# Hybrid model: gated mixing, attention, feed-forward, convolution, top-k indexed attention

A Trainium2 kernel in raw Bass, and a series of changes to it. Each change is traced through the code, then its result is given.

The kernel is written as five instruction streams, one for each engine, and every order between them is an explicit semaphore wait. The sync engine streams weights into an eight-slot `ring` and, for the two feed-forward passes, into a two-way `fring`; the scalar engine loads the input, the constants and the parameter rows, which the tensor engine turns into columns. The tensor engine writes products into the eight banks `pb`, and the vector and scalar engines evacuate them, doing norms, softmax, gating and convolution. Each feed-forward pass runs eleven steps and also accumulates the modulation vector from `f_ada`. Two final layers score positions with index heads, pick the top 64 by repeated `v.max` and `v.match_replace`, and attend under that mask.

## The inputs

The reference program's inputs, by name, type and shape:

~~~text
x: float32 [1, 256, 1024]
a_norm: float32 [1, 1024]
a_w_in: float32 [1, 1024, 3080]
a_b_gates: float32 [1, 2, 4]
a_h_norm: float32 [1, 1024]
a_w_out: float32 [1, 1024, 1024]
kv_norm: float32 [1024]
w_kv: float32 [1024, 2048]
k_norm: float32 [128]
b_norm: float32 [1, 1024]
b_w_q: float32 [1, 1024, 1024]
b_q_norm: float32 [1, 128]
b_w_o: float32 [1, 1024, 1024]
f_norm: float32 [2, 1024]
f_w_up: float32 [2, 1024, 5632]
f_conv_w: float32 [2, 3, 5632]
f_conv_b: float32 [2, 5632]
f_w_down: float32 [2, 2816, 1024]
c_2: float32 [1, 1024]
w_ada_2: float32 [2, 1024, 3072]
b_ada_2: float32 [2, 3072]
g_pre_2: float32 [2, 1024]
w_in_2: float32 [2, 1024, 2504]
conv_w_2: float32 [2, 31, 512]
conv_b_2: float32 [2, 512]
conv_ln_g_2: float32 [2, 512]
conv_ln_b_2: float32 [2, 512]
w_pw2_2: float32 [2, 512, 512]
q_norm_g_2: float32 [2, 256]
w_uq_2: float32 [2, 256, 1024]
w_qidx_2: float32 [2, 256, 512]
kv_norm_g_2: float32 [2, 128]
w_uv_2: float32 [2, 8, 128, 64]
rel_bias_2: float32 [32, 8]
w_out_2: float32 [2, 1024, 1024]
g_post_2: float32 [2, 1024]
~~~

## The kernel

This version passes the check below. Parts that the changes do not touch are left out, as marked.

~~~python
from contextlib import ExitStack
import numpy as np
import concourse.bass as bass
from concourse import mybir
F32 = mybir.dt.float32
ALU = mybir.AluOpType
ACT = mybir.ActivationFunctionType
AX = mybir.AxisListType
P = 128
T = 256
TB = T // P
D = 1024
DC = D // P
EPS = 1e-6
M_HEADS, M_DQK, M_DV = 4, 128, 256
A_HEADS, A_DH = 8, 128
ROT = A_DH // 4
HALF = ROT // 2
D_FF = 2816
FF_STEPS = D_FF // 256
DEPTH = 2
D_CONV, TAPS = 512, 31
CC = D_CONV // P
IDX_HEADS, D_IDX = 8, 64
TOPK = 64
IDX_ORDER = ((0, 2), (1, 3), (4, 6), (5, 7), (0, 2, 4, 6), (1, 3, 5, 7))
BUCKETS, MAX_DISTANCE = 32, 128
NEG = -1e30
CAUSAL = -3.0e38
PICKED = -3.4e38
RING = 8
DIAG = P + T
COLS = {}
_n = 0
for _name, _rows in ([("f_conv_w0", 132), ("f_conv_b0", 44), ("f_conv_w1", 132), ("f_conv_b1", 44),
                      ("a_norm", 8), ("f_norm", 16), ("kv_norm", 8), ("b_norm", 8), ("a_h_norm", 8),
                      ("k_norm", 1), ("b_q_norm", 1), ("c_2", 8), ("b_ada_2", 48), ("g_pre_2", 16),
                      ("conv_w_2", 248), ("conv_b_2", 8), ("conv_ln_g_2", 8), ("conv_ln_b_2", 8),
                      ("q_norm_g_2", 4), ("kv_norm_g_2", 2), ("g_post_2", 16)]):
    COLS[_name] = (_n, _rows)
    _n += _rows
NCOL = -(-_n // P) * P
PIECES = []
for _name, (_at, _rows) in COLS.items():
    _done = 0
    while _done < _rows:
        _m = min(_rows - _done, P - (_at + _done) % P)
        PIECES.append((_name, _done, _at + _done, _m))
        _done += _m
NTURN = NCOL // P
CONST = {}
_n = 0
for _name, _w in (("ident", P), ("flip", P), ("mask_st", T), ("mask_ts", DIAG), ("mask_top", DIAG),
                  ("cos", TB * HALF), ("sin", TB * HALF), ("head_col", 16), ("head_row", 4 * P),
                  ("bucket", 3 * P)):
    CONST[_name] = (_n, _w)
    _n += _w
NCONST = _n
def shape_constants():
    c = np.zeros((P, NCONST), np.float32)
    def put(name, a):
        c[:a.shape[0], CONST[name][0]:CONST[name][0] + a.shape[1]] = a
# ... lines 63 to 91 left out
def model(nc, I, out):
    with ExitStack() as ctx:
        def sb(name, shape):
            return ctx.enter_context(nc.sbuf_tensor(name, shape, F32))
        sems = {}
        def S(name):
            if name not in sems:
                sems[name] = ctx.enter_context(nc.semaphore(name))
            return sems[name]
# ... lines 101 to 117 left out
        pb = [ctx.enter_context(nc.psum_tensor(f"bank{i}", [P, 512], F32)) for i in range(8)]
        def W(a, b):
            return work[:, a:b]
        def pc(name, w, at=0):
            a = CONST[name][0] + at
            return consts[:, a:a + w]
        def col(name, i):
            return cols[:, bass.ds(COLS[name][0] + i, 1)]
        def three(ap, n):
            return ap.rearrange("p (a b) -> p a b", a=n)
# ... lines 128 to 140 left out
        scratch = nc.dram_tensor("bias_rows", (8, 3 * P), F32)
# ... lines 142 to 193 left out
        def cut(w, c, n=256):
            return w.rearrange("(k p) n -> p k n", p=P)[:, :, c:c + n]
        def slot(n):
            return ring[:, n % RING, :]
        def slot8(n):
            return slot(n).rearrange("p (k n) -> p k n", k=8)
        HQ = M_HEADS * M_DQK
# ... lines 201 to 206 left out
        O_VAL, O_GATE, O_GC, O_CQ, O_KV, O_KI, O_WI, O_GA = 0, 512, 1024, 1536, 1792, 1920, 1984, 1992
# ... lines 208 to 219 left out
            loads.append([(slot(n + 11).rearrange("p (k n) -> p k n", k=CC),
                           I["w_pw2_2"][l].rearrange("(k p) n -> p k n", p=P))])
            loads += [[(slot8(n + 12 + i), cut(I["w_out_2"][l], 256 * i))] for i in range(4)]
        landed = [0] * RING
        ring_count = []
        for n, parts in enumerate(loads):
            landed[n % RING] += 16 * len(parts)
            ring_count.append(landed[n % RING])
        def arrived(eng, n):
            eng.wait_ge(S(f"ring{n % RING}"), ring_count[n])
        def product(eng, n):
            eng.wait_ge(S("product"), n + 1)
        block = ctx.enter_context(nc.Block())
        @block.sync
        def _(sp):
            def load(n):
                if n >= RING:
                    product(sp, n - RING)
                for dst, src in loads[n]:
                    sp.dma_start(dst, src).then_inc(S(f"ring{n % RING}"), 16)
            def load_ffn(f, i, par, first):
                up = I["f_w_up"][f].rearrange("(k p) n -> p k n", p=P)
                down = I["f_w_down"][f].rearrange("(k p) n -> p k n", p=P)
                g = FF_STEPS * f + i
                if not first:
                    sp.wait_ge(S("up_done"), g - 1)
                for j, c in enumerate((i * 256, D_FF + i * 256)):
                    sp.dma_start(fring[:, par, j, :].rearrange("p (k n) -> p k n", k=8),
                                 up[:, :, bass.ds(c, 256)]).then_inc(S(f"f_up{par}"), 16)
                if not first:
                    sp.wait_ge(S("down_done"), g - 1)
                sp.dma_start(fring[:, par, 2, :].rearrange("p (k n) -> p k n", k=2),
                             down[:, bass.ds(2 * i, 2), :]).then_inc(S(f"f_down{par}"), 16)
            def load_ada(l, k):
                src = I["w_ada_2"][l].rearrange("(k p) n -> p k n", p=P)
                for half in range(2):
                    sp.wait_ge(S("ada_free"), 2 * (8 * l + k) + half + 1)
                    sp.dma_start(f_ada[:, half, :].unsqueeze(1),
                                 src[:, bass.ds(k, 1), 1536 * half:1536 * half + 1536])\
                        .then_inc(S(f"ada{half}"), 16)
            def ffn_loads(f):
                sp.wait_ge(S("up_done"), FF_STEPS * f + 1)
                with sp.Fori(0, 4) as j:
                    for s in range(2):
                        load_ffn(f, 2 * j + s + 2, (FF_STEPS * f + s) % 2, False)
                        load_ada(f, 2 * j + s)
                load_ffn(f, FF_STEPS - 1, (FF_STEPS * f + FF_STEPS - 1) % 2, False)
            for n in range(RING):
                if n == 2:
                    sp.wait_ge(S("param_in"), 16 * len(PIECES))
                load(n)
            load_ffn(0, 0, 0, True)
            load_ffn(0, 1, 1, True)
            for n in range(8, 24):
                load(n)
            ffn_loads(0)
            load_ffn(1, 0, 1, False)
            load_ffn(1, 1, 0, False)
            for n in range(24, 40):
                load(n)
            ffn_loads(1)
            sp.wait_ge(S("down_done"), 2 * FF_STEPS)
            sp.wait_ge(S("rows_out"), 16)
            sp.dma_start(skew, bass.AP(scratch, 0, [[1, P], [3 * P, 8], [1, T]])).then_inc(S("skew_in"), 16)
            for l in range(DEPTH):
                if l > 0:
                    sp.wait_ge(S("uv_done"), 2 * l)
                w = I["w_in_2"][l].rearrange("(k p) n -> p k n", p=P)
                sp.dma_start(w_widx, w[:, :, O_WI:O_WI + 8]).then_inc(S("small_in"), 16)
                sp.dma_start(w_qidx, I["w_qidx_2"][l].rearrange("(k p) n -> p k n", p=P))\
                    .then_inc(S("small_in"), 16)
                sp.dma_start(w_uv, I["w_uv_2"][l].rearrange("h p n -> p h n")).then_inc(S("small_in"), 16)
                for n in (range(40, 48) if l == 0 else range(48, 64)):
                    load(n)
            sp.wait_ge(S("y_cp"), 4)
            sp.dma_start(out[0].rearrange("(b p) n -> p b n", p=P), y_rows).then_inc(S("stored"), 16)
            sp.wait_ge(S("stored"), 16)
        @block.gpsimd
        def _(pool):
            nc.gpsimd.memset(ones[:, :], 1.0).then_inc(S("ones_set"), 1)
            nc.gpsimd.memset(m_gw[:, :, :], 0.0).then_inc(S("gw_zero"), 1)
            for l in range(DEPTH):
                for h in range(8):
                    n = 8 * l + h
                    pool.wait_ge(S("kmask_done"), l + 1)
                    if h == 0:
                        pool.wait_ge(S("bias_cp"), 8)
                    if n >= 2:
                        pool.wait_ge(S("sc_read"), 8 + n - 1)
                    nc.gpsimd.tensor_tensor(am[h % 2], biasT[:, h, :], kmask, ALU.add)\
                        .then_inc(S("am_done"), 1)
        @block.scalar
        def _(act):
            done = [0]
            def link(ins):
                done[0] = done[0] + 1
                ins.then_inc(S("act_step"), 1)
                return done[0]
            def after(n):
                act.wait_ge(S("act_step"), n)
            def root(nn, src, tmp, dst):
                act.wait_ge(S("ms_done"), nn + 1)
                if nn >= 1:
                    act.wait_ge(S("rstd_done"), nn)
                after(link(nc.scalar.activation(tmp, src, ACT.Ln)))
                nc.scalar.activation(dst, tmp, ACT.Exp, scale=-0.5).then_inc(S("guess_done"), 1)
            def squares(k):
                for half in range(2):
                    act.wait_ge(S("h_ready"), k + 1)
                    nc.scalar.activation(sq[:, 4 * half:4 * half + 4, :], hT[:, 4 * half:4 * half + 4, :],
                                         ACT.Square).then_inc(S("sq_done"), 1)
            act.dma_start(x_rows[:, 0, :], I["x"][0, 0:P, :]).then_inc(S("x_in"), 16)
            act.dma_start(x_rows[:, 1, :], I["x"][0, P:T, :]).then_inc(S("x_in"), 16)
            act.dma_start(consts[:, :], I["consts"]).then_inc(S("const_in"), 16)
            flat = {"f_conv_w0": I["f_conv_w"][0].rearrange("j (c p) -> j c p", p=P),
                    "f_conv_w1": I["f_conv_w"][1].rearrange("j (c p) -> j c p", p=P),
                    "f_conv_b0": I["f_conv_b"][0].rearrange("(c p) -> c p", p=P),
                    "f_conv_b1": I["f_conv_b"][1].rearrange("(c p) -> c p", p=P)}
            for name, first, r, m in PIECES:
                src = I[name] if name in I else flat[name]
                if name in ("kv_norm", "k_norm"):
                    src = src.rearrange("(c p) -> c p", p=P)
                elif name == "conv_w_2":
                    src = src.rearrange("l j (c p) -> (l j c) p", p=P)
                elif name in I:
                    src = src.rearrange("l (c p) -> (l c) p", p=P)
                elif "conv_w" in name:
                    src = src.rearrange("j c p -> (j c) p")
                act.dma_start(pstage[r % P:r % P + m, r // P, :], src[first:first + m, :])\
                    .then_inc(S("param_in"), 16)
            act.wait_ge(S("gw_zero"), 1)
            w = I["a_w_in"][0].rearrange("(k p) n -> p k n", p=P)
            act.dma_start(m_gw[:, :, 0:4], w[:, :, 3072:3076]).then_inc(S("gw_in"), 16)
            act.dma_start(m_gw[:, :, 32:36], w[:, :, 3076:3080]).then_inc(S("gw_in"), 16)
            act.dma_start(sml[0:4, 160:161], I["a_b_gates"][0, 0, :].unsqueeze(1)).then_inc(S("gb_in"), 16)
            act.dma_start(sml[32:36, 160:161], I["a_b_gates"][0, 1, :].unsqueeze(1)).then_inc(S("gb_in"), 16)
            act.dma_start(sml[0:BUCKETS, 161:169], I["rel_bias_2"]).then_inc(S("rb_in"), 16)
            act.dma_start(sml[:, 64:96], I["k_norm"][0:ROT].partition_broadcast(P)).then_inc(S("gbc_in"), 16)
            act.dma_start(sml[:, 96:128], I["b_q_norm"][0, 0:ROT].partition_broadcast(P)).then_inc(S("gbc_in"), 16)
            act.wait_ge(S("params_turned"), 2)
            nc.scalar.activation(cols[:, 0:512], pb[4][:, :], ACT.Copy).then_inc(S("cols_done"), 1)
            nc.scalar.activation(cols[:, 512:NCOL], pb[5][:, 0:NCOL - 512], ACT.Copy)\
# ... lines 362 to 383 left out
            def decay(h):
                act.wait_ge(S("m_tmp"), h + 1)
                if h == 0:
                    act.wait_ge(S("ccol_done"), 1)
                e = m_e[h % 2]
                nc.scalar.activation(e[:, 0:T], e[:, 0:T], ACT.Exp, bias=sml[:, h:h + 1])\
                    .then_inc(S("m_exp"), 1)
                nc.scalar.activation(e[:, T:DIAG], e[:, T:DIAG], ACT.Exp, bias=sml[:, 4 + h:5 + h])\
                    .then_inc(S("m_exp"), 1)
            def numer(h):
                act.wait_ge(S("m_num_done"), h + 1)
                bank = pb[h % 2][:, :].rearrange("p (a b) -> p a b", a=2)
                nc.scalar.activation(m_num[:, 2 * h:2 * h + 2, :], bank, ACT.Copy).then_inc(S("m_num_out"), 1)
                if h >= 2:
                    act.wait_ge(S("m_sqs"), h - 1)
                nc.scalar.activation(m_sqn[:, 2 * (h % 2):2 * (h % 2) + 2, :], bank, ACT.Square)\
                    .then_inc(S("m_num_out"), 1)
# ... lines 401 to 410 left out
            def ffn(f):
                def step(g, i, par):
                    act.wait_ge(S("u_ready"), g + 1)
                    act.wait_ge(S("act_ready"), g)
                    for v in range(2):
                        for c in range(2):
                            n = 22 * v + 2 * i + c
                            nc.scalar.activation(f_t[v][:, c, :], f_u[:, v, c, 0:T], ACT.Identity,
                                                 bias=col(f"f_conv_b{f}", n),
                                                 scale=col(f"f_conv_w{f}", n)).then_inc(S("tap0_done"), 1)
                    act.wait_ge(S("gate_conv"), g + 1)
                    nc.scalar.activation(f_sg.rearrange("p (a b) -> p a b", a=2), f_t[1], ACT.Silu)\
                        .then_inc(S("silu_done"), 1)
                g0 = FF_STEPS * f
                for i in (0, 1):
                    step(g0 + i, i, (g0 + i) % 2)
                with act.Fori(0, 4) as j:
                    for s in range(2):
                        i = 2 * j + s + 2
                        step(g0 + i, i, (g0 + s) % 2)
                step(g0 + FF_STEPS - 1, FF_STEPS - 1, (g0 + FF_STEPS - 1) % 2)
# ... lines 432 to 439 left out
            def rows_out(s):
                product(act, 16 + s)
                dst = (a_kt, a_qt, a_v)[s // 4]
                for b in range(TB):
                    c = 256 * (s % 4)
                    nc.scalar.activation(dst[:, b, c:c + 256], pb[banks[s]][:, 256 * b:256 * b + 256],
                                         ACT.Copy, scale=rcol[:, b:b + 1]).then_inc(S("tok_out"), 1)
# ... lines 447 to 471 left out
            def attention(a, oT):
                for n in range(10):
                    if n < 8:
                        h = 8 * a + n
                        act.wait_ge(S("max_done"), h + 1)
                        for b, (x, y) in enumerate(((0, P), (P, DIAG))):
                            at = 136 + 2 * (n % 2) + b
                            nc.scalar.activation(p_sb[n % 2][:, x:y], sc_sb[n % 2][:, x:y], ACT.Exp,
                                                 bias=sml[:, at:at + 1], accum_out=sml[:, at + 4:at + 5])\
                                .then_inc(S("exp_done"), 1)
                    if 1 <= n < 9:
                        h = 8 * a + n - 1
                        act.wait_ge(S("p_turned"), h + 1)
                        nc.scalar.activation(pt_sb[(n - 1) % 2], pb[2 + (n - 1) % 2][:, 0:DIAG], ACT.Copy)\
                            .then_inc(S("pt_out"), 1)
                    if n >= 2:
                        h = 8 * a + n - 2
                        act.wait_ge(S("o_done"), h + 1)
                        nc.scalar.activation(oT[:, n - 2, :], pb[4 + n % 2][:, 0:T], ACT.Copy)\
                            .then_inc(S("o_out"), 1)
# ... lines 492 to 495 left out
            for m in range(2):
                act.wait_ge(S("bias_turned"), m + 1)
                for half in range(2):
                    src = three(pb[2 * m + half][:, :], 2)
                    dst = biasT[:, 4 * m + 2 * half:4 * m + 2 * half + 2, :]
                    nc.scalar.activation(dst[:, :, 0:P], src[:, :, P:T], ACT.Copy).then_inc(S("bias_cp"), 1)
                    nc.scalar.activation(dst[:, :, P:DIAG], src, ACT.Copy).then_inc(S("bias_cp"), 1)
            def layer(l):
                nn = 7 + 4 * l
# ... lines 505 to 535 left out
                for r in range(6):
                    act.wait_ge(S("idx_done"), 6 * l + r + 1)
                    if r >= 2 or l > 0:
                        act.wait_ge(S("relu_read"), 6 * l + r - 1)
                    nc.scalar.activation(relu[r % 2], pb[(4, 5, 6, 7, 2, 3)[r]][:, :], ACT.Relu)\
                        .then_inc(S("relu_done"), 1)
# ... lines 542 to 548 left out
                for c in range(CC):
# ... lines 550 to 552 left out
                    nc.scalar.activation(b_y[:, c, :], b_a[:, c, 0:T], ACT.Identity,
                                         bias=col("conv_b_2", 4 * l + c),
                                         scale=col("conv_w_2", 124 * l + c)).then_inc(S("conv0_done"), 1)
                act.wait_ge(S("yn_done"), l + 1)
                nc.scalar.activation(sq[:, 0:4, :], b_yn, ACT.Square).then_inc(S("ynsq_done"), 1)
# ... lines 558 to 577 left out
        def _(pe):
            mm = nc.tensor.matmul
            def feat(n, bank, x, w=None, nk=DC, chunks=2, at=0, x_ready=None, last_of_slot=True):
                w = slot8(n) if w is None else w
                arrived(pe, n)
                for c in range(chunks):
                    for k in range(nk):
                        if c == 0 and x_ready is not None:
                            x_ready(k)
                        last = mm(bank[:, T * c:T * (c + 1)], w[:, k, at + P * c:at + P * (c + 1)], x[:, k, :],
                                  start=(k == 0), stop=(k == nk - 1))
                return last.then_inc(S("product"), 1) if last_of_slot else last
            def token(n, bank, x, x_ready=None):
                arrived(pe, n)
                for b in range(TB):
                    for k in range(DC):
                        if b == 0 and x_ready is not None:
                            x_ready(k)
                        last = mm(bank[:, T * b:T * (b + 1)], x[:, k, P * b:P * (b + 1)], slot8(n)[:, k, :],
                                  start=(k == 0), stop=(k == DC - 1))
                last.then_inc(S("product"), 1)
            def ss(n, bank, src=None):
                pe.wait_ge(S("sum_done"), n + 1)
                mm(bank, ones[:, 0:P], sq[:, 0, :] if src is None else src, start=True, stop=True)\
                    .then_inc(S("ss_done"), 1)
            def token_rstd(bank):
                for b in range(TB):
                    last = nc.tensor.transpose(bank[:, P * b:P * (b + 1)], rstd[:, P * b:P * (b + 1)], ident)
                last.then_inc(S("rcol_turned"), 1)
            def xg_ready(base):
                return lambda k: pe.wait_ge(S("xg_ready"), base + k + 1)
            pe.wait_ge(S("const_in"), 16)
            pe.wait_ge(S("x_in"), 32)
            for m in range(4):
                for c in range(2):
                    for b in range(TB):
                        last = nc.tensor.transpose(pb[m][:, T * c + P * b:T * c + P * b + P],
                                                   x_rows[:, b, P * (2 * m + c):P * (2 * m + c + 1)], ident)
                last.then_inc(S("x_turned"), 1)
            pe.wait_ge(S("param_in"), 16 * len(PIECES))
            for bank, r0, r1 in ((pb[4], 0, 4), (pb[5], 4, NTURN)):
                for r in range(r0, r1):
                    last = nc.tensor.transpose(bank[:, P * (r - r0):P * (r - r0 + 1)], pstage[:, r, :], ident)
                last.then_inc(S("params_turned"), 1)
            pe.wait_ge(S("rb_in"), 16)
            mm(pb[6][0:8, 0:3 * P], sml[0:BUCKETS, 161:169], pc("bucket", 3 * P)[0:BUCKETS, :],
               start=True, stop=True).then_inc(S("rowsT_done"), 1)
            pe.wait_ge(S("ones_set"), 1)
            feat(0, pb[0], xg, x_ready=xg_ready(0))
            feat(1, pb[1], xg)
            pe.wait_ge(S("cols_done"), 2)
            ss(0, pb[5][:, 0:T])
# ... lines 630 to 634 left out
            last.then_inc(S("m_gate_proj"), 1)
            pe.wait_ge(S("rstd_done"), 1)
            token_rstd(pb[5])
            pe.wait_ge(S("rows_done"), 1)
# ... lines 639 to 650 left out
            def spread(h, row, sem):
                last = mm(pb[4 + h // 2][:, T * (h % 2):T * (h % 2 + 1)], head_row[:, P * h:P * (h + 1)], row,
                          start=True, stop=True)
                if h % 2:
                    last.then_inc(S(sem), 1)
# ... lines 656 to 669 left out
            def m_square_sum(h):
                pe.wait_ge(S("m_sqs"), h + 1)
                mm(pb[6][0:4, T:2 * T], pc("head_col", 16)[:, 4 * h:4 * h + 4], m_sqn[:, 2 * (h % 2), :],
                   start=False, stop=(h == 3), skip_group_check=True).then_inc(S("m_sums"), 1)
# ... lines 674 to 695 left out
                if h < 2:
                    m_scores(h + 2)
                if h >= 1:
                    m_square_sum(h - 1)
            m_square_sum(3)
            pe.wait_ge(S("rstd_done"), 2)
            for h in range(4):
                spread(h, rows[0:4, 7, :], "f_spread")
            pe.wait_ge(S("m_num_out"), 8)
            for m in range(4):
                feat(12 + m, pb[m], m_y,
                     x_ready=(lambda k: pe.wait_ge(S("m_y_done"), k // 2 + 1)) if m == 0 else None)
            def ffn(f, nth):
                g0 = FF_STEPS * f
                def up(g, par, turn, x_ready=None):
                    if x_ready is None:
                        pe.wait_ge(S("u_ready"), g - 1)
                    pe.wait_ge(S(f"f_up{par}"), 32 * turn)
                    for j in range(2):
                        w = fring[:, par, j, :].rearrange("p (k n) -> p k n", k=8)
                        for c in range(2):
                            for k in range(DC):
                                if x_ready is not None and j == 0 and c == 0:
                                    x_ready(k)
                                last = mm(pb[4 + 2 * par + j][:, T * c:T * (c + 1)], w[:, k, P * c:P * (c + 1)],
                                          xg[:, k, :], start=(k == 0), stop=(k == DC - 1))
                    last.then_inc(S("up_done"), 1)
                def down(g, par, turn, first=False, end=False):
                    pe.wait_ge(S(f"f_down{par}"), 16 * turn)
                    pe.wait_ge(S("act_ready"), g + 1)
                    w = fring[:, par, 2, :].rearrange("p (k n) -> p k n", k=2)
                    for k in range(2):
                        for m in range(DC):
                            last = mm(pb[m // 2][:, T * (m % 2):T * (m % 2 + 1)], w[:, k, P * m:P * (m + 1)],
                                      f_act[:, par, T * k:T * (k + 1)],
                                      start=(first and k == 0 and m % 2 == 0), stop=(end and k == 1),
                                      skip_group_check=True)
                    last.then_inc(S("down_done"), 1)
                p = g0 % 2
                up(g0, p, g0 // 2 + 1, x_ready=xg_ready(8 + 16 * f))
                ss(nth, pb[6 - 2 * p][:, 0:T])
                pe.wait_ge(S("rstd_done"), 3 + 4 * f)
                if f == 0:
                    up(1, 1, 1, x_ready=lambda k: None)
                else:
                    pe.wait_ge(S("u_ready"), g0 - 0)
                    up(g0 + 1, 1 - p, (g0 + 1) // 2 + 1, x_ready=lambda k: None)
                down(g0, p, g0 // 2 + 1, first=True)
                with pe.Fori(0, 4) as j:
                    for s in range(2):
                        g = 2 * j + (g0 + s + 2)
                        up(g, (g0 + s) % 2, j + ((g0 + s) // 2 + 2))
                        down(g - 1, (g0 + s + 1) % 2, j + ((g0 + s - 1) // 2 + 2))
                g = g0 + FF_STEPS - 1
                up(g, g % 2, g // 2 + 1)
                down(g - 1, (g - 1) % 2, (g - 1) // 2 + 1)
                down(g, g % 2, g // 2 + 1, end=True)
                pe.wait_ge(S("u_ready"), g + 1)
                pe.wait_ge(S("ada_free"), 2 + 16 * (f + 1))
                for m in range(6):
                    if m >= 4:
                        pe.wait_ge(S("mod_red"), 6 * f + m - 3)
                    for c in range(4):
                        last = nc.tensor.transpose(pb[4 + m % 4][:, P * c:P * (c + 1)],
                                                   f_acc[:, P * (4 * m + c):P * (4 * m + c + 1)], ident)
                    last.then_inc(S("ada_turned"), 1)
            ffn(0, 1)
            def attention(a, q, k, v, between=None):
                for n in range(10):
                    if n < 8:
                        h = 8 * a + n
                        if n >= 2:
                            pe.wait_ge(S("sc_read"), h - 1)
                        bank = pb[n % 2]
                        mm(bank[:, 0:P], q[:, n, 0:P], k(n)[:, 0:P], start=True, stop=True)
                        mm(bank[:, P:DIAG], q[:, n, P:T], k(n)[:, 0:T], start=True, stop=True)\
                            .then_inc(S("scores_done"), 1)
                    if 1 <= n < 9:
                        h = 8 * a + n - 1
                        pe.wait_ge(S("p_ready"), h + 1)
                        if n >= 3:
                            pe.wait_ge(S("pt_out"), h - 1)
                        bank = pb[2 + (n - 1) % 2]
                        for x in (0, P, 2 * P):
                            last = nc.tensor.transpose(bank[:, x:x + P], p_sb[(n - 1) % 2][:, x:x + P], ident)
                        last.then_inc(S("p_turned"), 1)
                    if n >= 2:
                        h = 8 * a + n - 2
                        pe.wait_ge(S("pt_out"), h + 1)
                        if n >= 4:
                            pe.wait_ge(S("o_out"), h - 1)
                        pt = pt_sb[n % 2]
                        bank = pb[4 + n % 2]
                        mm(bank[:, 0:T], v(0, n - 2), pt[:, 0:T], start=True, stop=False)
                        mm(bank[:, P:T], v(1, n - 2), pt[:, T:DIAG], start=False, stop=True)\
                            .then_inc(S("o_done"), 1)
            pe.wait_ge(S("mod_red"), 6)
            token(16, pb[0], xg, x_ready=xg_ready(16))
            ss(2, pb[7][:, 0:T])
            token(17, pb[1], xg)
            pe.wait_ge(S("rstd_done"), 4)
            token_rstd(pb[7])
            token(18, pb[2], xg)
            token(19, pb[3], xg)
            token(20, pb[4], a_xq, x_ready=lambda k: pe.wait_ge(S("xq_ready"), k + 1))
            token(21, pb[5], a_xq)
            token(22, pb[6], a_xq)
            for s, bank in ((7, 0), (8, 1), (9, 2), (10, 3), (11, 4)):
                pe.wait_ge(S("tok_out"), 2 * (s - 7 if s < 11 else 4) + 2)
                token(16 + s, pb[bank], a_xq if s == 7 else xg)
            for i, src in ((0, a_kt), (1, a_qt)):
# ... lines 807 to 829 left out
            pe.wait_ge(S("h_ready"), 5)
            pe.wait_ge(S("mod_red"), 12)
            skew_f = skew.rearrange("p h t -> p (h t)")
            for m in range(4):
# ... lines 834 to 837 left out
            def layer(l):
# ... lines 839 to 841 left out
                ss(ns, pb[7][:, 0:T])
                feat(n, pb[0], xg, x_ready=lambda k: pe.wait_ge(S("xs_done"), 8 * l + k + 1))
                feat(n + 1, pb[1], xg)
                pe.wait_ge(S("small_in"), 48 * (l + 1))
# ... lines 846 to 864 left out
                pe.wait_ge(S("wcol_done"), l + 1)
                feat(n + 4, pb[2], b_cqn, w=w_qidx, nk=2, at=0, last_of_slot=False).then_inc(S("qi_proj"), 1)
                pe.wait_ge(S("kvt_out"), l + 1)
                feat(n + 4, pb[3], b_cqn, w=w_qidx, nk=2, at=256, last_of_slot=False)\
# ... lines 869 to 905 left out
                for m in range(4):
                    feat(n + 12 + m, pb[m], y2,
                         x_ready=(lambda k: pe.wait_ge(S("y2_attn"), 2 * l + (k - 4) // 2 + 1) if k >= 4 else None)
                         if m == 0 else None)
                ss(ns + 4, pb[4][:, 0:T])
# ... lines 911 to 920 left out
        def _(dve):
            v = nc.vector
            done = [0, 0]
            def link(ins):
                ins.then_inc(S("dve_step"), 1)
                done[1] += 1
                return done[0] + done[1]
            def after(n):
                dve.wait_ge(S("dve_step"), n)
            def then(ins):
                after(link(ins))
            def mean_square(n, bank, dst, size):
                dve.wait_ge(S("ss_done"), n + 1)
                return v.tensor_scalar(dst, bank, 1.0 / size, EPS, ALU.mult, ALU.add)
            def newton(nn, a, y, t):
                dve.wait_ge(S("guess_done"), nn + 1)
                then(v.tensor_tensor(t, y, y, ALU.mult))
                then(v.tensor_tensor(t, t, a, ALU.mult))
                then(v.tensor_scalar(t, t, -0.5, 1.5, ALU.mult, ALU.add))
                v.tensor_tensor(y, y, t, ALU.mult).then_inc(S("rstd_done"), 1)
                dve.wait_ge(S("rstd_done"), nn + 1)
            def fold(x, n, last):
                while n > 2:
                    n //= 2
                    then(v.tensor_tensor(x[:, 0:n, :], x[:, 0:n, :], x[:, n:2 * n, :], ALU.add))
                v.tensor_tensor(x[:, 0, :], x[:, 0, :], x[:, 1, :], ALU.add).then_inc(S(last), 1)
            def gained(k, dst, name, sem, at=0):
                for c in range(DC):
                    v.tensor_scalar(dst[:, c, :], hT[:, c, :], col(name, at + c), None, ALU.mult)\
                        .then_inc(S(sem), 1)
            def residual_norm(n, nn):
                dve.wait_ge(S("sq_done"), 2 * (n if n < 4 else 4 + (n - 4) // 5) + 2)
                fold(sq, DC, "sum_done")
            def add_output(first):
                for m in range(4):
                    product(dve, first + m)
                    x = hT[:, 2 * m:2 * m + 2, :]
                    last = v.tensor_tensor(x, x, three(pb[m][:, :], 2), ALU.add)
                    n = link(last)
                after(n)
# ... lines 961 to 1001 left out
            def m_decay(h):
                dve.wait_ge(S("m_spread"), h // 2 + 1)
                if h >= 2:
                    dve.wait_ge(S("m_p"), h - 1)
                src = pb[4 + h // 2][:, T * (h % 2):T * (h % 2 + 1)]
                e = m_e[h % 2]
                v.tensor_tensor(e[:, 0:T], src, pc("mask_st", T), ALU.add)
                v.tensor_tensor(e[:, T:DIAG], src[:, P:T], pc("mask_st", P), ALU.add).then_inc(S("m_tmp"), 1)
# ... lines 1010 to 1057 left out
            def ffn(f, nth, nn):
# ... lines 1059 to 1066 left out
                def step(g, i, par, ada=None):
# ... lines 1068 to 1073 left out
                    for tap in (1, 2):
                        marks = [] if tap == 1 else marks
                        new = []
                        for q in (1, 0):
                            for c in range(2):
# ... lines 1079 to 1086 left out
                                if tap == 2 and q == 1 and c == 1:
                                    ins.then_inc(S("gate_conv"), 1)
                                    new.append(None)
                                else:
                                    new.append(link(ins))
                        marks = new
                    if ada is not None:
                        for half in range(2):
# ... lines 1095 to 1097 left out
                            ins = v.scalar_tensor_tensor(acc, f_ada[:, half, :], k, acc, ALU.mult, ALU.add)
                            ins.then_inc(S("ada_free"), 1)
                            dve.wait_ge(S("ada_free"), ada_turn(g, half))
                    dve.wait_ge(S("silu_done"), g + 1)
# ... lines 1102 to 1106 left out
                def ada_turn(g, half):
                    return 2 + 16 * f + 2 * (g - g0 - 2) + half + 1
# ... lines 1109 to 1123 left out
                step(g0 + i, i, (g0 + i) % 2)
                dve.wait_ge(S("down_done"), g0 + FF_STEPS)
                for m in range(4):
                    x = hT[:, 2 * m:2 * m + 2, :]
                    n = link(v.tensor_tensor(x, x, three(pb[m][:, :], 2), ALU.add))
                after(n)
            def modulation(l):
                for m in range(6):
                    dve.wait_ge(S("ada_turned"), 6 * l + m + 1)
                    v.tensor_reduce(mod[:, l, 4 * m:4 * m + 4],
                                    pb[4 + m % 4][:, :].rearrange("p (c k) -> p c k", c=4), AX.X, ALU.add)\
                        .then_inc(S("mod_red"), 1)
                dve.wait_ge(S("mod_red"), 6 * l + 6)
                a = COLS["b_ada_2"][0] + 24 * l
                then(v.tensor_tensor(mod[:, l, :], mod[:, l, :], cols[:, a:a + 24], ALU.add))
# ... lines 1139 to 1177 left out
            def attention(a, scale, added):
                for n in range(9):
                    if n < 8:
                        h = 8 * a + n
                        dve.wait_ge(S("scores_done"), h + 1)
                        if n >= 2:
                            dve.wait_ge(S("exp_done"), 2 * (h - 1))
                        x = sc_sb[n % 2]
                        v.scalar_tensor_tensor(x, pb[n % 2][:, 0:DIAG], scale, added(n), ALU.mult, ALU.add)\
                            .then_inc(S("sc_read"), 1)
                        dve.wait_ge(S("sc_read"), h + 1)
                        at = 136 + 2 * (n % 2)
                        v.tensor_reduce(sml[:, at:at + 1], x[:, 0:P], AX.X, ALU.max, negate=True)
                        v.tensor_reduce(sml[:, at + 1:at + 2], x[:, P:DIAG], AX.X, ALU.max, negate=True)\
                            .then_inc(S("max_done"), 1)
                    if n >= 1:
                        h = 8 * a + n - 1
                        dve.wait_ge(S("exp_done"), 2 * (h + 1))
                        p, at = p_sb[(n - 1) % 2], 140 + 2 * ((n - 1) % 2)
                        then(v.reciprocal(sml[:, at + 4:at + 6], sml[:, at:at + 2]))
                        v.tensor_scalar(p[:, 0:P], p[:, 0:P], sml[:, at + 4:at + 5], None, ALU.mult)
                        v.tensor_scalar(p[:, P:DIAG], p[:, P:DIAG], sml[:, at + 5:at + 6], None, ALU.mult)\
                            .then_inc(S("p_ready"), 1)
# ... lines 1201 to 1205 left out
            def layer(l):
# ... lines 1207 to 1229 left out
                v.scalar_tensor_tensor(b_kvn, b_kv, col("kv_norm_g_2", l), rstd[:, T:2 * T],
                                       ALU.mult, ALU.mult).then_inc(S("cqn_done"), 1)
                dve.wait_ge(S("wcol_turned"), l + 1)
                v.tensor_scalar(wcol, pb[2][:, 0:16].rearrange("p (a b) -> p a b", a=TB),
                                IDX_HEADS ** -0.5 * D_IDX ** -0.5, None, ALU.mult).then_inc(S("wcol_done"), 1)
                def glu(i):
                    dve.wait_ge(S("glu_gate"), 2 * l + i + 1)
                    product(dve, n + (2, 5)[i])
                    v.tensor_tensor(b_a[:, 2 * i:2 * i + 2, TAPS - 1:TAPS - 1 + T], three(pb[0][:, :], 2), b_sg,
                                    ALU.mult).then_inc(S("glu_done"), 1)
                glu(0)
                dve.wait_ge(S("wcol_done"), l + 1)
                for r, heads in enumerate(IDX_ORDER):
                    b = 1 if r < 4 else 0
                    wide = P * (b + 1)
                    acc = ts[:, P:DIAG] if b else ts[:, 0:P]
                    dve.wait_ge(S("relu_done"), 6 * l + r + 1)
                    for i, h in enumerate(heads):
                        prev = acc
                        if i > 0:
                            after(last)
                        elif r in (0, 4):
                            prev = pc("mask_top", DIAG)[:, P:DIAG] if b else pc("mask_top", P)
                        else:
                            dve.wait_ge(S("relu_read"), 6 * l + r)
                        ins = v.scalar_tensor_tensor(acc, relu[r % 2][:, wide * i:wide * (i + 1)],
                                                     wcol[:, b, h:h + 1], prev, ALU.mult, ALU.add)
                        if i < len(heads) - 1:
                            last = link(ins)
                        else:
                            ins.then_inc(S("relu_read"), 1)
                dve.wait_ge(S("relu_read"), 6 * l + 6)
                for _ in range(TOPK // 8):
                    m = [link(v.max(best[:, b, :], ts[:, P * b:DIAG if b else P])) for b in range(TB)]
                    for b in range(TB):
                        after(m[b])
                        x = ts[:, P:DIAG] if b else ts[:, 0:P]
                        m[b] = link(v.match_replace(x, best[:, b, :], x, PICKED))
                    after(m[1])
                then(v.tensor_scalar(kmask, ts, -3.2e38, NEG, ALU.is_gt, ALU.mult))
                v.tensor_tensor(kmask, kmask, pc("mask_ts", DIAG), ALU.add).then_inc(S("kmask_done"), 1)
                glu(1)
                marks = [None] * CC
                for tap in range(1, TAPS):
# ... lines 1274 to 1298 left out
                for m in range(2):
                    x = y2[:, 2 * m:2 * m + 2, :]
                    ins = v.tensor_tensor(x, x, three(pb[m][:, :], 2), ALU.mult)
                ins.then_inc(S("y2_conv"), 1)
                def masked(h):
                    dve.wait_ge(S("am_done"), 8 * l + h + 1)
                    return am[h % 2]
# ... lines 1306 to 1317 left out
                for half in range(2):
                    after(marks[4 * half + 3])
                    x = hT[:, 4 * half:4 * half + 4, :]
                    ins = v.tensor_tensor(x, x, b_yT[:, 4 * half:4 * half + 4, :], ALU.add)
                ins.then_inc(S("h_ready"), 1)
            for l in range(DEPTH):
                layer(l)
INPUTS = ["x", "a_norm", "a_w_in", "a_b_gates", "a_h_norm", "a_w_out", "kv_norm", "w_kv", "k_norm", "b_norm",
# ... lines 1326 to 1329 left out
def kernel(**inputs):
# ... lines 1331 to 1334 left out
    for name in INPUTS:
        a = np.ascontiguousarray(inputs[name])
        arrays[f"in_{name}"] = a
        handles[name] = nc.dram_tensor(f"in_{name}", a.shape, mybir.dt.from_np(a.dtype), kind="ExternalInput").ap()
    a = shape_constants()
    arrays["in_consts"] = a
    handles["consts"] = nc.dram_tensor("in_consts", a.shape, F32, kind="ExternalInput").ap()
    out = nc.dram_tensor("out", (1, T, D), F32, kind="ExternalOutput").ap()
# ... lines 1343 to 1345 left out
~~~

## The check

Each version is built for the chip and then run in the instruction-level simulator with its race detector on. The run must end, and the outputs must be finite and agree with the reference within bounds. A version can fail by a data race (a PSUM bank conflict among them), a semaphore race, a deadlock, NaN or inf, wrong values, a read of memory that it has not written, or a refusal by the build. The simulator fills memory that was never written with NaN and refuses most reads of bytes that still belong to an earlier tile.

## Change 1, to the kernel above

~~~diff
--- before.py
+++ after.py
@@ -261,12 +261,10 @@
                 sp.wait_ge(S("up_done"), FF_STEPS * f + 1)
                 with sp.Fori(0, 4) as j:
                     for s in range(2):
+                        load_ada(f, 2 * j + s)
                         load_ffn(f, 2 * j + s + 2, (FF_STEPS * f + s) % 2, False)
-                        load_ada(f, 2 * j + s)
                 load_ffn(f, FF_STEPS - 1, (FF_STEPS * f + FF_STEPS - 1) % 2, False)
             for n in range(RING):
-                if n == 2:
-                    sp.wait_ge(S("param_in"), 16 * len(PIECES))
                 load(n)
             load_ffn(0, 0, 0, True)
             load_ffn(0, 1, 1, True)
~~~

The change moves load_ada ahead of load_ffn inside the loop of ffn_loads and drops the wait on param_in before the third ring load. Two things are to be checked: whether each ada_free count that load_ada awaits can be reached without the load_ffn now queued behind it, and whether the ring slots filled by load(2) onward share no bytes with pstage while the parameters are in use.

`load_ada(l, k)` waits for `2 * (8 * l + k) + half + 1` on `ada_free`. For f = 0, `ada_turn` numbers the vector engine's own increments 3 and 4 in step g0 + 2, up to 17 and 18 in step g0 + 9, so counts 1 and 2 precede the first accumulation. Block k therefore awaits the accumulation of block k - 1, made in step k + 1. That step needs the weights of `load_ffn(f, k + 1)`, issued before the loop for k = 0 and one turn earlier otherwise. The call now queued behind, for k + 2, feeds only a later step. For f = 1 the first waits, 17 and 18, are met by step 9 of the first pass. Every count can be reached.

The deleted wait saw parameter rows land. The transposes reading `pstage[:, r, :]` start only after that same count, and no sync line waits for `params_turned`; `load(8)` is the first held, by product 0. In the kernel above, given as passing, loads 2 to 7 and both first `load_ffn` calls were already unordered against those reads, so they share no bytes with `pstage`. The tensor engine keeps its own full wait.

Verdict: it passes the check.

Result: the version passed the check.

## Change 2, on top of change 1

~~~diff
--- before.py
+++ after.py
@@ -40,13 +40,6 @@
     COLS[_name] = (_n, _rows)
     _n += _rows
 NCOL = -(-_n // P) * P
-PIECES = []
-for _name, (_at, _rows) in COLS.items():
-    _done = 0
-    while _done < _rows:
-        _m = min(_rows - _done, P - (_at + _done) % P)
-        PIECES.append((_name, _done, _at + _done, _m))
-        _done += _m
 NTURN = NCOL // P
 CONST = {}
 _n = 0
@@ -229,6 +222,7 @@
             eng.wait_ge(S(f"ring{n % RING}"), ring_count[n])
         def product(eng, n):
             eng.wait_ge(S("product"), n + 1)
+        param_total = [0]
         block = ctx.enter_context(nc.Block())
         @block.sync
         def _(sp):
@@ -333,18 +327,26 @@
                     "f_conv_w1": I["f_conv_w"][1].rearrange("j (c p) -> j c p", p=P),
                     "f_conv_b0": I["f_conv_b"][0].rearrange("(c p) -> c p", p=P),
                     "f_conv_b1": I["f_conv_b"][1].rearrange("(c p) -> c p", p=P)}
-            for name, first, r, m in PIECES:
+            n_param = 0
+            for name, (at, n) in COLS.items():
                 src = I[name] if name in I else flat[name]
                 if name in ("kv_norm", "k_norm"):
                     src = src.rearrange("(c p) -> c p", p=P)
+                elif name in I and name != "conv_w_2":
+                    src = src.rearrange("l (c p) -> (l c) p", p=P)
                 elif name == "conv_w_2":
                     src = src.rearrange("l j (c p) -> (l j c) p", p=P)
-                elif name in I:
-                    src = src.rearrange("l (c p) -> (l c) p", p=P)
                 elif "conv_w" in name:
                     src = src.rearrange("j c p -> (j c) p")
-                act.dma_start(pstage[r % P:r % P + m, r // P, :], src[first:first + m, :])\
-                    .then_inc(S("param_in"), 16)
+                done_rows = 0
+                while done_rows < n:
+                    r = at + done_rows
+                    m = min(n - done_rows, P - r % P)
+                    act.dma_start(pstage[r % P:r % P + m, r // P, :], src[done_rows:done_rows + m, :])\
+                        .then_inc(S("param_in"), 16)
+                    n_param += 1
+                    done_rows += m
+            param_total[0] = 16 * n_param
             act.wait_ge(S("gw_zero"), 1)
             w = I["a_w_in"][0].rearrange("(k p) n -> p k n", p=P)
             act.dma_start(m_gw[:, :, 0:4], w[:, :, 3072:3076]).then_inc(S("gw_in"), 16)
@@ -612,7 +614,7 @@
                         last = nc.tensor.transpose(pb[m][:, T * c + P * b:T * c + P * b + P],
                                                    x_rows[:, b, P * (2 * m + c):P * (2 * m + c + 1)], ident)
                 last.then_inc(S("x_turned"), 1)
-            pe.wait_ge(S("param_in"), 16 * len(PIECES))
+            pe.wait_ge(S("param_in"), param_total[0])
             for bank, r0, r1 in ((pb[4], 0, 4), (pb[5], 4, NTURN)):
                 for r in range(r0, r1):
                     last = nc.tensor.transpose(bank[:, P * (r - r0):P * (r - r0 + 1)], pstage[:, r, :], ident)
@@ -1237,6 +1239,7 @@
                                     ALU.mult).then_inc(S("glu_done"), 1)
                 glu(0)
                 dve.wait_ge(S("wcol_done"), l + 1)
+                marks = {}
                 for r, heads in enumerate(IDX_ORDER):
                     b = 1 if r < 4 else 0
                     wide = P * (b + 1)
@@ -1244,19 +1247,19 @@
                     dve.wait_ge(S("relu_done"), 6 * l + r + 1)
                     for i, h in enumerate(heads):
                         prev = acc
-                        if i > 0:
-                            after(last)
-                        elif r in (0, 4):
+                        if b in marks:
+                            after(marks[b])
+                        else:
                             prev = pc("mask_top", DIAG)[:, P:DIAG] if b else pc("mask_top", P)
-                        else:
-                            dve.wait_ge(S("relu_read"), 6 * l + r)
                         ins = v.scalar_tensor_tensor(acc, relu[r % 2][:, wide * i:wide * (i + 1)],
                                                      wcol[:, b, h:h + 1], prev, ALU.mult, ALU.add)
-                        if i < len(heads) - 1:
+                        if i == len(heads) - 1:
                             last = link(ins)
                         else:
-                            ins.then_inc(S("relu_read"), 1)
-                dve.wait_ge(S("relu_read"), 6 * l + 6)
+                            last = link(ins)
+                        marks[b] = last
+                    after(last)
+                    v.tensor_copy(best[:, 0, 0:1], wcol[:, 0, 0:1]).then_inc(S("relu_read"), 1)
                 for _ in range(TOPK // 8):
                     m = [link(v.max(best[:, b, :], ts[:, P * b:DIAG if b else P])) for b in range(TB)]
                     for b in range(TB):
~~~

The change replaces PIECES with a count kept in param_total, and orders the index accumulation through marks, with a tensor_copy into best raising relu_read. Two things are to be checked: whether param_total[0] holds the full count when the tensor engine's wait is built, and whether the tensor_copy raises relu_read only after the round's reads of relu and is ordered with other accesses to best.

The scalar body stands above the tensor engine's body and is built first; it sets `param_total[0] = 16 * n_param` after its loop. The inner loop cuts at the same multiples of 128, so `n_param` is 25 and the tensor engine waits for 400, every increment there is.

In the index loop each accumulation is linked on `dve_step`, and `after(marks[b])` holds the next one on the same rows. `after(last)` then precedes the `tensor_copy`, so `relu_read` rises only when the round's reads of `relu` have finished, six times a layer.

The copy also writes `best[:, 0, 0:1]`. It raises `relu_read`, not `dve_step`, and the diff deletes `dve.wait_ge(S("relu_read"), 6 * l + 6)`. After the sixth round, `after(last)` covers the accumulation just before the copy and nothing covers the copy itself. The very next vector instruction is `v.max(best[:, 0, :], ts[:, 0:P])`, which writes the same element. The Vector page of the Trainium skill says that the drain between two instructions is no data-visibility fence, so two writes to `best` stand unordered: a data race.

Verdict: it fails with a data race.

Result: the version failed with a data race.

~~~text
RaceCondition: Single-core race (core 0)
WRITE(fring) without proper synchronization with prior op WRITE(fring) which is DVE instruction #594, but this WRITE is only synchronized with DVE instructions through #593.
Prior Instruction I-5015 : DVE TensorCopy wait:S[dve_step]>=285 out=[dt.float32@fring_set+11344:[[12288, 128], [1, 1]]] in=[dt.float32@fring_set+11328:[[12288, 128], [1, 1]]]  update:S[relu_read]++1
Current Instruction I-5016 : DVE Max out=[dt.float32@fring_set+11344:[[12288, 128], [1, 8]]] in=[dt.float32@fring_set+9920:[[12288, 128], [1, 128]]]  update:S[dve_step]++1
~~~

## Change 3, to the kernel above

~~~diff
--- before.py
+++ after.py
@@ -705,6 +705,13 @@
             for m in range(4):
                 feat(12 + m, pb[m], m_y,
                      x_ready=(lambda k: pe.wait_ge(S("m_y_done"), k // 2 + 1)) if m == 0 else None)
+            def turn_ada(f, m):
+                if m >= 4:
+                    pe.wait_ge(S("mod_red"), 6 * f + m - 3)
+                for c in range(4):
+                    last = nc.tensor.transpose(pb[4 + m % 4][:, P * c:P * (c + 1)],
+                                               f_acc[:, P * (4 * m + c):P * (4 * m + c + 1)], ident)
+                last.then_inc(S("ada_turned"), 1)
             def ffn(f, nth):
                 g0 = FF_STEPS * f
                 def up(g, par, turn, x_ready=None):
@@ -733,13 +740,8 @@
                     last.then_inc(S("down_done"), 1)
                 p = g0 % 2
                 up(g0, p, g0 // 2 + 1, x_ready=xg_ready(8 + 16 * f))
-                ss(nth, pb[6 - 2 * p][:, 0:T])
-                pe.wait_ge(S("rstd_done"), 3 + 4 * f)
-                if f == 0:
-                    up(1, 1, 1, x_ready=lambda k: None)
-                else:
-                    pe.wait_ge(S("u_ready"), g0 - 0)
-                    up(g0 + 1, 1 - p, (g0 + 1) // 2 + 1, x_ready=lambda k: None)
+                ss(nth, pb[0][:, 0:T])
+                up(g0 + 1, 1 - p, (g0 + 1) // 2 + 1, x_ready=lambda k: None)
                 down(g0, p, g0 // 2 + 1, first=True)
                 with pe.Fori(0, 4) as j:
                     for s in range(2):
@@ -752,20 +754,15 @@
                 down(g, g % 2, g // 2 + 1, end=True)
                 pe.wait_ge(S("u_ready"), g + 1)
                 pe.wait_ge(S("ada_free"), 2 + 16 * (f + 1))
-                for m in range(6):
-                    if m >= 4:
-                        pe.wait_ge(S("mod_red"), 6 * f + m - 3)
-                    for c in range(4):
-                        last = nc.tensor.transpose(pb[4 + m % 4][:, P * c:P * (c + 1)],
-                                                   f_acc[:, P * (4 * m + c):P * (4 * m + c + 1)], ident)
-                    last.then_inc(S("ada_turned"), 1)
+                for m in range(4):
+                    turn_ada(f, m)
             ffn(0, 1)
             def attention(a, q, k, v, between=None):
                 for n in range(10):
                     if n < 8:
                         h = 8 * a + n
                         if n >= 2:
-                            pe.wait_ge(S("sc_read"), h - 1)
+                            pe.wait_ge(S("max_done"), h - 1)
                         bank = pb[n % 2]
                         mm(bank[:, 0:P], q[:, n, 0:P], k(n)[:, 0:P], start=True, stop=True)
                         mm(bank[:, P:DIAG], q[:, n, P:T], k(n)[:, 0:T], start=True, stop=True)\
~~~

The change factors the transposes into turn_ada, calls it for four blocks in ffn, moves the ss output to pb[0], drops two waits before the second up, and makes attention await max_done. Two things are to be checked: whether ada_turned reaches every count modulation awaits, and whether the vector engine reads the sum from the bank ss writes before down overwrites it.

`turn_ada` raises `ada_turned` once per call and is called with m from 0 to 3, so the first pass brings the count to 4. `modulation` awaits `6 * l + m + 1` for six values of m, that is 5 and 6 as well. `mod_red` would stop at 4 while the tensor engine waits for 6 before `token(16, ...)`, a deadlock. These transposes come only after all eleven steps, so something earlier is met first.

In `ffn(0, 1)`, g0 and p are 0. The removed line put the sum of squares in `pb[6 - 2 * p]`, which is `pb[6]`; the new one puts it in `pb[0]`. The diff changes no vector line, and in the passing kernel the vector engine had to read the sum where `ss` wrote it, so `mean_square` still takes its input from `pb[6]` after `ss_done` reaches 2. The next call, `up(g0 + 1, 1 - p, ...)`, has par 1 and writes `pb[4 + 2 * par + j]`, banks 6 and 7. The wait on `rstd_done`, which held it until the sum had been used, is gone, and `up` skips `u_ready` when `x_ready` is given. After `ss` the tensor engine waits only for the weights on `f_up1` and then writes bank 6, with nothing ordering that against the vector engine's read: a bank conflict, and the value read is not the sum.

Verdict: it fails with a data race.

Result: the version failed with a data race.

~~~text
PsumBankConflict: PSUM bank conflict (core 0): DVE READ(bank6) and the earlier PE WRITE(bank6) both use PSUM bank 6, partitions 0-31, and nothing orders them: the earlier instruction is PE instruction #370 and engine DVE is only synchronized with PE instructions through #369. Two engines may not access one 2048-byte PSUM bank within the same 32-partition quadrant at the same time, reads included and whether or not their bytes overlap (here partitions 0-127 on PE and 0-127 on DVE): the bank is one single-ported RAM per partition and the hardware does not arbitrate. On trn2 the NEFF runs to completion and NRT reports TRAINIUM_NC_ERROR_TYPE_PSUM_COLLISION (NRT_EXEC_COMPLETED_WITH_ERR, code 1004), a colliding read can return corrupted data and a colliding Activation or DVE write is mostly dropped; measured for every pairing of a PE write, an Activation read or write and a DVE read or write in one block, clean across quadrants and across banks. Order the two with a semaphore wait, or put them on different banks. (neuron-cc's scheduler fences such pairs, in a pass concourse does not run; Tile serializes the accesses to each PSUM bank.)
[cut]
~~~
